# A change to a kernel

A Trainium2 kernel in raw Bass. Each change is traced through the code before it is run; then its result is given, and at the end why.

## The inputs

From the reference program:

~~~python
D_MODEL = 2048
BATCH = 1
SEQ = 256
DEPTH = 1
CONV_CH = 1024
CONV_K = 31
N_HEADS = 8
QK_NOPE = 128
QK_ROPE = 64
V_HEAD = 128
QK_HEAD = QK_NOPE + QK_ROPE
Q_LORA = 768
KV_LORA = 512
ATTN_CH = N_HEADS * V_HEAD
MIX_WIDTH = CONV_CH + ATTN_CH
IN_COLS = 2 * CONV_CH + Q_LORA + KV_LORA + QK_ROPE
ROPE_THETA = 10000.0
Q_BLOCK = 128
D_FF = ((8 * D_MODEL // 3 + 255) // 256) * 256
EPS = 1e-6
HEAD_DIM = 128
N_GDN_HEADS = 8
N_MOBA_HEADS = 8
GDN_WIDTH = N_GDN_HEADS * HEAD_DIM
MOBA_WIDTH = N_MOBA_HEADS * HEAD_DIM
MIX_WIDTH_2 = GDN_WIDTH + MOBA_WIDTH
IN_PROJ_WIDTH = 4 * GDN_WIDTH + 2 * N_GDN_HEADS + 3 * MOBA_WIDTH
GDN_CONV = 4
GDN_CHUNK = 64
MOBA_BLOCK = 256
MOBA_TOPK = 3
MOBA_Q_CHUNK = 64
REL_BUCKETS = 32
REL_MAX_DIST = 128
MEM_LEN = 256
N_XATTN_HEADS = 4
XATTN_WIDTH = N_XATTN_HEADS * HEAD_DIM
D_FF_2 = 5632
FFN_CONV = 3
NEG = -1e30
_drawn_inputs = setup_inputs
def setup_inputs(seed=0):
    out = dict(first_inputs(seed))
    for name, value in second_inputs(seed + 1).items():
        if name != "x":
            out[name + "_2"] = value
    return out
def setup_inputs(seed=0):
    import zlib
    import numpy as np
    out = dict(_drawn_inputs(seed))
    spreads = {}
    factors = {'conv_ln_b': 3.629,
     'mix_norm_g_2': 4.787,
     'gdn_norm_g_2': 8.0,
     'moba_norm_g_2': 23.018,
     'xattn_norm_g_2': 8.0,
     'mem_norm_g_2': 8.0,
     'ffn_norm_g_2': 6.32,
     'ffn_conv_b_2': 22.25,
     'final_norm_g_2': 8.026}
    for name, (base, spread) in spreads.items():
        noise = np.random.default_rng([zlib.crc32(name.encode()), seed]).standard_normal(out[name].shape)
        drawn = base * np.exp(spread * noise) if base else spread * noise
        out[name] = __import__('jax').numpy.asarray(drawn.astype(out[name].dtype))
    for name, factor in factors.items():
        out[name] = (out[name] * factor).astype(out[name].dtype)
    return out
~~~

## The kernel

This version passes the check below. Parts that the changes do not touch are left out, as marked.

~~~python
import math
from contextlib import ExitStack
import numpy as np
import concourse.bass as bass
from concourse import mybir
F32 = mybir.dt.float32
F32R = mybir.dt.float32r
I32 = mybir.dt.int32
ACT = mybir.ActivationFunctionType
ALU = mybir.AluOpType
AX = mybir.AxisListType
P = 128
T = 256
TT = T // P
D = 2048
DC = D // P
# ... lines 17 to 21 left out
CONV_K = 31
CC = 8
# ... lines 24 to 26 left out
MAX_DIST = 128
NEG = -1e30
# ... lines 29 to 35 stand in the diff
for _name, _n in [("pre_mix", 16), ("q_norm", 6), ("kv_norm", 4), ("conv_b", 8), ("conv_ln_g", 8),
                  ("conv_ln_b", 8), ("conv_out", 8), ("attn_out", 8), ("post_mix", 16), ("pre_ffn", 16),
# ... lines 38 to 75 left out
class Gemm:
    def __init__(self, name, turns, groups, x, scale=None):
        self.name, self.turns, self.groups, self.x, self.scale = name, turns, groups, x, scale
        self.tiles = sum(g["tiles"] for g in groups)
        self.banks = sum(len(g["at"]) for g in groups)
class Milestones:
    def __init__(self, sem, names):
        self.sem, self.names, self.n = sem, names, 0
    def reach(self, ins, name):
        assert self.names[self.n] == name, (self.names[self.n], name)
        self.n += 1
        ins.then_inc(self.sem, 1)
    def wait(self, eng, name):
        eng.wait_ge(self.sem, self.names.index(name) + 1)
class Chain:
    def __init__(self, sem):
        self.sem, self.n = sem, 0
    def step(self, ins):
        self.n += 1
        ins.then_inc(self.sem, 1)
    def sync(self, eng):
        eng.wait_ge(self.sem, self.n)
# ... lines 98 to 100 left out
def build(nc, A, out):
    with ExitStack() as ctx:
# ... lines 103 to 109 left out
        def sb(name, shape, dt=F32, at=None):
            return nc.alloc_sbuf_tensor_at(name, shape, dt, offset=at)
        top = [base]
        def room(nbytes):
            a = top[0]
            top[0] += (nbytes + 31) // 32 * 32
            assert top[0] <= nc.sbuf_usable_end, (top[0], nc.sbuf_usable_end)
            return a
        xt = sb("xt", [P, DC, T], F32, room(16 * KB))
        a_x2 = room(32 * KB)
        x2 = sb("x2", [P, DC, 2, T], F32R, a_x2)
        tx = sb("tx", [P, 32, T], F32, a_x2)
# ... lines 122 to 128 stand in the diff
        cols = sb("cols", [P, NCOL], F32, room(4 * NCOL))
        ident = sb("ident_s", [P, P], F32, room(4 * P))
# ... lines 131 to 133 left out
        up = sb("up", [P, 4, T], F32, room(4 * KB))
        rs_x = sb("rs_x", [P, T], F32, room(KB))
# ... lines 136 to 139 left out
        def col(name, k=0, n=1, rows=P):
            b, size = COLUMNS[name]
            return cols[0:rows, b + k:b + k + n]
        ps = ctx.enter_context(nc.psum_tensor("ps", [P, 8, W], F32))
        eps_c = col("eps")
        M1 = 0
        MEM = 57
        Z1 = 0
        U1, Q1, K1, V1, VN1, O1 = 27, 36, 48, 56, 64, 72
# ... lines 149 to 153 left out
        ZA, ZZ, BA, ZB = 0, 24, 32, 33
# ... lines 155 to 158 left out
        XK, XV, XVN, XQ, XO = 0, 4, 8, 12, 16
# ... lines 160 to 167 left out
        def w_cols(w, at, width):
            v = w.rearrange("(c p) n -> p c n", p=P)
            return lambda i, k0, kn: [(slice(0, kn), slice(0, width), v[:, k0:k0 + kn, at:at + width])]
        def w_loop(w, at, step=W):
            v = w.rearrange("(c p) n -> p c n", p=P)
            return lambda i, k0, kn: [(slice(0, kn), slice(0, W), v[:, k0:k0 + kn, bass.ds(i * step + at, W)])]
        def w_heads(w, per, h0, n, off, width):
            v = w.rearrange("(c p) (h d) -> p c h d", p=P, d=per)
            return lambda i, k0, kn: [
                (k, slice(0, n * width), v[:, k0 + k, h0:h0 + n, off:off + width]) for k in range(kn)]
        FULL = [0, 128, 256, 384]
        def group(src, tiles, kc=KC, at=FULL, banks=0, out=None, kind="z", parts=1):
            return dict(src=src, tiles=tiles, kc=kc, at=at, banks=banks, out=out, kind=kind, parts=parts)
        def group_of(g, j):
            for gr in g.groups:
                if gr["t"] <= j < gr["t"] + gr["tiles"]:
                    return gr, j - gr["t"]
        def gr_parts(g, j):
            return group_of(g, j)[0]["parts"]
        def x2c(k):
            return x2[:, k], x2[:, k, 0, :]
# ... lines 189 to 244 stand in the diff
            hidden += g.turns if g.name.startswith("ffn") else 0
        w_loaded = [sem(f"w_loaded{s}") for s in range(RAW)]
        hi_done = sem("hi_done")
        lo_done = sem("lo_done")
        products = sem("products")
        half_out = sem("half_out")
        bank_free = sem("bank_free")
        group_out = sem("group_out")
        gate_act = sem("gate_act")
        hid_hi = sem("hid_hi")
        hid_pre = sem("hid_pre")
# ... lines 256 to 273 stand in the diff
                return RAW
            ns = [g.tiles] + ([g.before.tiles] if g.before else [])
            return min(n - max(k for k in range(n) if k % RAW == j) + j for n in ns)
        def load(sp, g):
# ... lines 278 to 284 stand in the diff
                body(0)
# ... lines 286 to 326 stand in the diff
            e = g.e0 + gr["e"] + i * g.banks
            M = len(gr["at"])
            f = g.f0 + i
            kind = gr["kind"]
            if kind == "add":
                _, base_c, step = gr["out"]
# ... lines 333 to 335 left out
                    nc.vector.tensor_tensor(xc(m), xc(m), ps[:, gr["banks"] + m, T:2 * T], ALU.add)\
                        .then_inc(add_half, 1)
                a0 = g.a0 + gr["e"] + i * g.banks
                for m in range(M):
                    dve.wait_ge(add_half, a0 + m + 1)
                    nc.vector.tensor_tensor(xc(m), xc(m), half[:, m, :], ALU.add).then_inc(bank_free, 1)
# ... lines 342 to 351 left out
            for m in range(M):
                dve.wait_ge(half_out, e + m + 1)
                nc.vector.tensor_tensor(dst(m), half[:, m, :], ps[:, gr["banks"] + m, T:2 * T], ALU.add)\
# ... lines 355 to 360 stand in the diff
                    .then_inc(group_out, 1)
            elif kind == "gate":
                nc.vector.tensor_tensor(gate[:], gate[:], bc(rs_x, 4), ALU.mult).then_inc(hid_pre, 1)
            elif kind == "gate2":
                nc.vector.tensor_tensor(gate[:], gate[:], bc(rs_x, 4), ALU.mult).then_inc(group_out, 1)
                dve.wait_ge(group_out, g.g0 + 1 + i)
                first_w = COLUMNS["ffn_conv"][0]
                for s in range(FFN_K):
                    for m in range(4):
# ... lines 370 to 377 left out
                        else:
                            dve.wait_ge(tap_done, 4 * FFN_K - 1 + i * (4 * FFN_K - 1))
                            nc.vector.scalar_tensor_tensor(
# ... lines 381 to 392 stand in the diff
                                            chunk(h2[:, :, 0, :], m, 4, i).bitcast(F32),
                                            ALU.subtract).then_inc(hid_lo, 1)
        def chunk(where, first, step, i, n=None):
            if isinstance(i, int):
                c = first + i * step
                return where[:, c, :] if n is None else where[:, c:c + n, :]
            c = bass.ds(i * step + first, n or 1)
# ... lines 400 to 458 stand in the diff
                            ("ffn2", 4), ("final", 4)]:
            before = list(STATS.values())
            STATS[name] = (len(before), sum(p for _, _, p in before), parts)
        PREPS = {}
        for name, n, first in [("x", 16, 0), ("q", 6, 0), ("kv", 4, 6), ("conv", 8, 0), ("attn", 8, 8),
                               ("ffn", 16, 0), ("mix2", 16, 0), ("gdn", 8, 0), ("moba", 8, 8), ("mem", 16, 0),
                               ("xq", 16, 0), ("xo", 4, 0), ("ffn2", 16, 0)]:
# ... lines 466 to 472 left out
        st_done = sem("st_done")
# ... lines 474 to 492 left out
        def prep_act(act, name, src, gain, ready=None, square=None, after=None):
            off, n, first = PREPS[name]
            if after:
                act.wait_ge(products, AHEAD_P + G[after].p0 + G[after].turns * G[after].products)
            for c in range(n):
                if ready:
                    act.wait_ge(*ready(c))
                if gain is None:
                    ins = nc.scalar.activation(x2[:, first + c, 0, :], src(c), ACT.Copy)
                else:
                    ins = nc.scalar.activation(x2[:, first + c, 0, :], src(c), ACT.Copy,
                                               scale=gain(c))
                ins.then_inc(x_hi, 1)
                if square and (c % 4 == 3 or c == n - 1):
                    square_act(act, square, c // 4, src, c - c // 4 * 4 + 1)
        def prep_dve(dve, name, src, gain, square=None):
            off, n, first = PREPS[name]
            for c in range(n):
                dve.wait_ge(x_hi, off + c + 1)
                hi = x2[:, first + c, 0, :].bitcast(F32)
                if gain is None:
                    ins = nc.vector.tensor_tensor(x2[:, first + c, 1, :], src(c), hi, ALU.subtract)
                else:
                    ins = nc.vector.scalar_tensor_tensor(x2[:, first + c, 1, :], src(c), gain(c), hi,
                                                         ALU.mult, ALU.subtract)
                ins.then_inc(x_lo, 1)
                if square and (c % 4 == 3 or c == n - 1):
                    reduce_dve(dve, square, c // 4, c - c // 4 * 4 + 1)
        def square_act(act, name, k, src, n, ready=None):
            _, before, _ = STATS[name]
# ... lines 523 to 542 left out
        def sum_pe(pe, name):
            r, before, parts = STATS[name]
            if r:
                pe.wait_ge(st_done, r)
            pe.wait_ge(summed, before + parts)
            for k in range(parts):
                last = nc.tensor.matmul(ps[:, 7, 0:T], ones[:], ssq[:, k, :], start=(k == 0), stop=(k == parts - 1))
            last.then_inc(st_sum, 1)
# ... lines 551 to 562 left out
        def refine_dve(dve, name, n, dst):
            r = STATS[name][0]
            dve.wait_ge(st_sum, r + 1)
            nc.vector.tensor_scalar(st_v[:], ps[:, 7, 0:T], 1.0 / n, EPS, ALU.mult, ALU.add).then_inc(st_var, 1)
# ... lines 567 to 570 left out
            nc.vector.tensor_tensor(dst, st_v[:], st_y[:], ALU.mult).then_inc(st_done, 1)
            dve.wait_ge(st_done, r + 1)
# ... lines 573 to 587 left out
        rope_o = Milestones(sem("rope_o"), ["qs", "ks", "qc", "kc", "q", "k"])
# ... lines 589 to 614 left out
        def rope_tables_act(act):
            rope.wait(act, "s2")
            act.wait_ge(dve_chain.sem, 1)
            rope_s.reach(nc.scalar.activation(ar[:, SIN, :], tmp_r, ACT.Sin), "sin")
            rope_s.reach(nc.scalar.activation(ar[:, COS, :], tmp_c, ACT.Sin), "cos")
        def rope_pe(pe):
            pe.wait_ge(group_out, G["ukv"].g0)
            for c in range(4):
                nc.tensor.matmul(ps[:, 4 + c, 0:T], rope_m[:, 0, :], ar[:, Q1 + 8 + c, :], start=True, stop=True)
            for k in range(2):
                last = nc.tensor.matmul(ps[:, 4 + k, T:2 * T], rope_m[:, 1 + k, :], ar[:, Z1 + 26, :],
                                        start=True, stop=True)
            rope_t.reach(last, "rot")
        def rope_dve(dve):
# ... lines 629 to 632 left out
            rope_o.reach(nc.vector.tensor_tensor(ar[:, 12, :], ps[:, 5, T:2 * T], ar[:, SIN, :], ALU.mult), "ks")
            rope_o.reach(nc.vector.tensor_tensor(q, q, bc(ar[:, COS, :], 4), ALU.mult), "qc")
            rope_o.reach(nc.vector.tensor_tensor(ar[:, KPE, :], ps[:, 4, T:2 * T], ar[:, COS, :], ALU.mult), "kc")
            rope_o.wait(dve, "kc")
# ... lines 637 to 672 stand in the diff
                self.q, self.k, self.v, self.vn, self.dst = q, k, v, vn, dst
# ... lines 674 to 695 left out
        def attention_pe(pe, a, ready):
# ... lines 697 to 709 left out
            def scores(h):
# ... lines 711 to 715 left out
                bank = ps[:, 4 + n % 2, :]
# ... lines 717 to 824 left out
        SPREADS = {"moba": (0, 1), "l2": (4, 2), "gdn": (12, 1)}
# ... lines 826 to 976 left out
            gv.reach(nc.vector.tensor_tensor(v0, v0, t1, ALU.add), "sp")
# ... lines 978 to 1172 left out
        def _(sp):
            sp.dma_start(xt[:], A["xt"]).then_inc(xt_loaded, 16)
            sp.dma_start(cols[:], A["cols"]).then_inc(cols_loaded, 16)
# ... lines 1176 to 1178 left out
        def _(pool):
# ... lines 1180 to 1190 left out
            pool.dma_start(ar[:, MEM:MEM + DC, :], A["mem"]).then_inc(mem_in, 16)
            pool.wait_ge(out_ready, DC)
            pool.dma_start(out, tx[:, 0:DC, :]).then_inc(out_done, 16)
# ... lines 1194 to 1199 left out
        def root(act, name):
            root_act(act, name, norm(name)[0])
        def refine(dve, name):
            refine_dve(dve, name, *norm(name))
# ... lines 1204 to 1211 left out
        @block.scalar
# ... lines 1213 to 1220 stand in the diff
                    square_act(act, name, k, src, 4, ready)
            act.wait_ge(aux_loaded, 16 * N_AUX)
# ... lines 1223 to 1233 stand in the diff
            root(act, "q")
# ... lines 1235 to 1245 left out
            for c in range(CC):
                nc.scalar.activation(ar[:, Z1 + c, :], ar[:, Z1 + c, :], ACT.Silu, bias=col("conv_ln_b", c),
                                     scale=col("conv_ln_g", c)).then_inc(ln_out, 1)
# ... lines 1249 to 1255 left out
            ahead_("ffn")
# ... lines 1257 to 1278 stand in the diff
            attention_act(act, ATTN["moba"])
# ... lines 1280 to 1284 left out
            prep_act(act, "moba", moba_src, lambda c: col("moba_norm"), lambda c: (hn_used, 4))
# ... lines 1286 to 1317 stand in the diff
                    reduce_dve(dve, name, k, 4, src)
# ... lines 1319 to 1324 left out
            def add_norm(name, src, gain):
# ... lines 1326 to 1328 left out
                for c in range(DC):
                    nc.vector.scalar_tensor_tensor(xt[:, c, :], src(c), col(gain, c), xt[:, c, :],
                                                   ALU.mult, ALU.add).then_inc(x_added, 1)
            dve.sem_inc(bank_free, AHEAD_B)
            dve.wait_ge(aux_loaded, 16 * N_AUX)
# ... lines 1334 to 1344 stand in the diff
            refine(dve, "q")
# ... lines 1346 to 1349 left out
            run_("ukv", filler)
# ... lines 1351 to 1358 stand in the diff
            dve.wait_ge(st_root, r + 1)
            nc.vector.tensor_tensor(span(u_src, 0, CC), span(u_src, 0, CC), bc(st_y, CC), ALU.subtract)\
                .then_inc(st_done, 1)
            dve.wait_ge(st_done, r + 1)
# ... lines 1363 to 1373 left out
            run_("w_out")
# ... lines 1375 to 1395 stand in the diff
            rel_dve(dve)
# ... lines 1397 to 1409 left out
            prep_dve(dve, "moba", moba_src, lambda c: col("moba_norm"))
# ... lines 1411 to 1434 stand in the diff
                nc.vector.scalar_tensor_tensor(tx[:, c, :], xt[:, c, :], col("final", c), st_y[:],
                                               ALU.mult, ALU.mult).then_inc(out_ready, 1)
        @block.tensor
        def _(pe):
# ... lines 1439 to 1446 stand in the diff
            multiply(pe, G["uq"])
            multiply(pe, G["ukv"])
            pe.wait_ge(st_done, STATS["kv"][0] + 1)
            rope_pe(pe)
            attention_pe(pe, ATTN["latent"], [lambda e: e.wait_ge(*groups_out("ukv")()),
                                              lambda e: rope_o.wait(e, "k")])
            for name in ("mean", "ln", "conv", "attn"):
                if name == "mean":
                    pe.wait_ge(o_kept, H)
# ... lines 1456 to 1467 stand in the diff
            rel_pe(pe)
            attention_pe(pe, ATTN["moba"], [lambda e: e.wait_ge(*groups_out("qkv_b")())])
            pe.wait_ge(o_kept, 2 * H)
            pe.wait_ge(biased, 2 * H)
# ... lines 1472 to 1474 left out
            pe.wait_ge(hn_used, 12)
# ... lines 1476 to 1491 stand in the diff
       "w_xq_2", "w_xkv_2", "w_xo_2", "w_gate_2", "w_up_2", "w_down_2", "rel_bias_2"]
# ... lines 1493 to 1495 left out
def layout(inputs):
# ... lines 1497 to 1508 left out
    parts = {k: _chunks(a[v]) for k, v in vec.items()}
    parts["conv_w"] = taps(a["conv_w"][0])
# ... lines 1511 to 1516 left out
    for k, (_, n) in COLUMNS.items():
# ... lines 1518 to 1535 left out
~~~

## The check

Each version is built for the chip and then run in the instruction-level simulator with its race detector on. The run must end, and the outputs must be finite and agree with the reference within bounds. A version can fail by a data race, a semaphore race, a deadlock, NaN or inf, wrong values, a read of memory that it has not written, or a refusal by the build. The simulator fills memory that was never written with NaN and refuses most reads of bytes that still belong to an earlier tile.

## Change 1, to the kernel above

~~~diff
--- before.py
+++ after.py
@@ -29,7 +29,8 @@
 W = 512
 KC = 4
 RAW = 4
-HIS = 2
+HALF = 2
+HIS = 4
 KB = 1024
 COLUMNS = {}
 _at = 0
@@ -122,7 +123,7 @@
         a_raw = room(RAW * 8 * KB)
         w_raw = sb("w_raw", [P, RAW, KC, W], F32, a_raw)
         w_lo = sb("w_lo", [P, RAW, KC, W], F32R, a_raw)
-        w_hi = sb("w_hi", [P, HIS, KC, W], F32R, room(HIS * 8 * KB))
+        w_hi = sb("w_hi", [P, HIS, HALF, W], F32R, room(HIS * 4 * KB))
         a_ar = room(88 * KB)
         h2 = sb("h2", [P, FC, 2, T], F32R, a_ar)
         ar = sb("ar", [P, 88, T], F32, a_ar)
@@ -189,56 +190,62 @@
         def h2c(k):
             return h2[:, k], h2[:, k, 0, :]
         GEMMS = [
-            Gemm("conv_in", 4, [group(w_loop(A["w_in"], 0), 4, out=(ar, Z1, 4))], x2c, rs_x),
+            Gemm("conv_in", 1, [group(w_cols(A["w_in"], c, W), 4, banks=b, out=(ar, Z1 + c // P, 0))
+                                for b, c in ((0, 0), (4, 1024), (0, 512), (4, 1536))], x2c, rs_x),
             Gemm("latents", 1, [group(w_cols(A["w_in"], 2048, W), 4, out=(ar, Z1 + 16, 0)),
-                                group(w_cols(A["w_in"], 2560, W), 4, out=(ar, Z1 + 20, 0)),
+                                group(w_cols(A["w_in"], 2560, W), 4, banks=4, out=(ar, Z1 + 20, 0)),
                                 group(w_cols(A["w_in"], 3072, 320), 4, at=[0, 128, 192], out=(ar, Z1 + 24, 0))],
                  x2c, rs_x),
             Gemm("uq", 1, [group(w_heads(A["w_uq"], 192, 0, 4, 0, 128), 2, 3, out=(ar, Q1, 0), parts=3),
-                           group(w_heads(A["w_uq"], 192, 4, 4, 0, 128), 2, 3, out=(ar, Q1 + 4, 0), parts=3),
+                           group(w_heads(A["w_uq"], 192, 4, 4, 0, 128), 2, 3, banks=4, out=(ar, Q1 + 4, 0), parts=3),
                            group(w_heads(A["w_uq"], 192, 0, 8, 128, 64), 2, 3, out=(ar, Q1 + 8, 0), parts=3)], x2c, rs_x),
             Gemm("ukv", 1, [group(w_heads(A["w_ukv"], 256, 0, 4, 0, 128), 1, out=(ar, K1, 0), parts=4),
-                            group(w_heads(A["w_ukv"], 256, 4, 4, 0, 128), 1, out=(ar, K1 + 4, 0), parts=4),
+                            group(w_heads(A["w_ukv"], 256, 4, 4, 0, 128), 1, banks=4, out=(ar, K1 + 4, 0), parts=4),
                             group(w_heads(A["w_ukv"], 256, 0, 4, 128, 128), 1, out=(ar, V1, 0), parts=4),
-                            group(w_heads(A["w_ukv"], 256, 4, 4, 128, 128), 1, out=(ar, V1 + 4, 0), parts=4)],
+                            group(w_heads(A["w_ukv"], 256, 4, 4, 128, 128), 1, banks=4, out=(ar, V1 + 4, 0), parts=4)],
                  lambda k: x2c(6 + k), rs_kv),
-            Gemm("w_out", 4, [group(w_loop(A["w_out"], 0), 4, out=(ar, M1, 4), kind="sum")], x2c),
+            Gemm("w_out", 2, [group(w_loop(A["w_out"], 0 + b * P, 2 * W), 4, banks=b, out=(ar, M1 + b, 8), kind="sum")
+                        for b in (0, 4)], x2c),
             Gemm("ffn", 11, [group(w_loop(A["w_gate"], 0), 4, kind="gate"),
                              group(w_loop(A["w_up"], 0), 4, banks=4, kind="up")], x2c, rs_x),
             Gemm("down", 2, [group(w_loop(A["w_down"], 0, 1024), 11, out=(tx, 16, 8), kind="sum"),
-                             group(w_loop(A["w_down"], 512, 1024), 11, out=(tx, 20, 8), kind="sum")], h2c),
-            Gemm("qkv_a", 6, [group(w_loop(A["w_in_2"], 0), 4, out=(ar, ZA, 4))], x2c, rs_x),
+                             group(w_loop(A["w_down"], 512, 1024), 11, banks=4, out=(tx, 20, 8), kind="sum")], h2c),
+            Gemm("qkv_a", 3, [group(w_loop(A["w_in_2"], 0 + b * P, 2 * W), 4, banks=b, out=(ar, ZA + b, 8))
+                        for b in (0, 4)], x2c, rs_x),
             Gemm("z_ba", 1, [group(w_cols(A["w_in_2"], 3072, W), 4, out=(ar, ZZ, 0)),
-                             group(w_cols(A["w_in_2"], 3584, W), 4, out=(ar, ZZ + 4, 0)),
+                             group(w_cols(A["w_in_2"], 3584, W), 4, banks=4, out=(ar, ZZ + 4, 0)),
                              group(w_cols(A["w_in_2"], 4096, 128), 4, at=[0], out=(ar, BA, 0))], x2c, rs_x),
-            Gemm("qkv_b", 6, [group(w_loop(A["w_in_2"], 4112), 4, out=(ar, ZB, 4))], x2c, rs_x),
-            Gemm("w_out_2", 4, [group(w_loop(A["w_out_2"], 0), 4, out=(xt, 0, 4), kind="add")], x2c),
-            Gemm("xkv", 2, [group(w_loop(A["w_xkv_2"], 0), 4, out=(ar, XK, 4))], x2c, rs_x),
+            Gemm("qkv_b", 3, [group(w_loop(A["w_in_2"], 4112 + b * P, 2 * W), 4, banks=b, out=(ar, ZB + b, 8))
+                        for b in (0, 4)], x2c, rs_x),
+            Gemm("w_out_2", 2, [group(w_loop(A["w_out_2"], 0 + b * P, 2 * W), 4, banks=b, out=(xt, 0 + b, 8), kind="add")
+                        for b in (0, 4)], x2c),
+            Gemm("xkv", 1, [group(w_cols(A["w_xkv_2"], b * P, W), 4, banks=b, out=(ar, XK + b, 0)) for b in (0, 4)], x2c, rs_x),
             Gemm("xq", 1, [group(w_cols(A["w_xq_2"], 0, W), 4, out=(ar, XQ, 0))], x2c, rs_x),
-            Gemm("xo", 1, [group(w_cols(A["w_xo_2"], 512 * n, W), 1, out=(xt, 4 * n, 0), kind="add")
+            Gemm("xo", 1, [group(w_cols(A["w_xo_2"], 512 * n, W), 1, banks=4 * (n % 2), out=(xt, 4 * n, 0), kind="add")
                            for n in range(4)], x2c),
             Gemm("ffn_2", 11, [group(w_loop(A["w_gate_2"], 0), 4, kind="gate2"),
                                group(w_loop(A["w_up_2"], 0), 4, banks=4, kind="up")], x2c, rs_x),
             Gemm("down_2", 2, [group(w_loop(A["w_down_2"], 0, 1024), 11, out=(xt, 0, 8), kind="add"),
-                               group(w_loop(A["w_down_2"], 512, 1024), 11, out=(xt, 4, 8), kind="add")], h2c),
+                               group(w_loop(A["w_down_2"], 512, 1024), 11, banks=4, out=(xt, 4, 8), kind="add")], h2c),
         ]
         G = {g.name: g for g in GEMMS}
         tiles = prods = banks = groups = hidden = 0
         slots = [0] * RAW
         for n, g in enumerate(GEMMS):
             g.before = GEMMS[n - 1] if n else None
-            g.t0, g.p0, g.e0, g.g0, g.f0, g.slot0 = tiles, prods, banks, groups, hidden, list(slots)
+            g.u0, g.p0, g.e0, g.g0, g.f0, g.slot0 = tiles, prods, banks, groups, hidden, list(slots)
             at = bank = 0
-            g.per_tile = []
+            g.per_unit = []
             for k, gr in enumerate(g.groups):
                 gr["t"], gr["e"], gr["n"] = at, bank, k
                 at += gr["tiles"]
                 bank += len(gr["at"])
-                g.per_tile += [len(gr["at"])] * gr["tiles"]
-            g.products = sum(g.per_tile)
+                g.per_unit += [len(gr["at"])] * (2 * gr["tiles"])
+            g.units = 2 * g.tiles
+            g.products = sum(g.per_unit)
             g.slot_per = [sum(gr_parts(g, j) for j in range(g.tiles) if j % RAW == s) for s in range(RAW)]
             slots = [a + g.turns * b for a, b in zip(slots, g.slot_per)]
-            tiles += g.turns * g.tiles
+            tiles += g.turns * 2 * g.tiles
             prods += g.turns * g.products
             banks += g.turns * g.banks
             groups += g.turns * len([gr for gr in g.groups if gr["kind"] in ("z", "gate2")])
@@ -256,18 +263,18 @@
         hid_lo = sem("hid_lo")
         add_half = sem("add_half")
         tap_done = sem("tap_done")
-        AHEAD_P, AHEAD_B = RAW * 4, 8
+        AHEAD_P, AHEAD_B = 2 * RAW * 4, 8
         def landed(g, i, j):
             s = j % RAW
             n = sum(gr_parts(g, k) for k in range(j + 1) if k % RAW == s)
             return 16 * (g.slot0[s] + n) + i * (16 * g.slot_per[s])
-        def used(g, i, j, lag):
-            own = g.per_tile[:j]
-            if lag <= j:
-                back = sum(own[j - lag + 1:])
+        def used(g, i, u, lag):
+            own = g.per_unit[:u]
+            if lag <= u:
+                back = sum(own[u - lag + 1:])
             else:
-                tails = ([g.per_tile] if g.turns > 1 or not g.before else []) + ([g.before.per_tile] if g.before else [])
-                back = min(sum((t + own)[len(t) + j - lag + 1:]) for t in tails)
+                tails = ([g.per_unit] if g.turns > 1 or not g.before else []) + ([g.before.per_unit] if g.before else [])
+                back = min(sum((t + own)[len(t) + u - lag + 1:]) for t in tails)
             return AHEAD_P + g.p0 + sum(own) - back + i * g.products
         def slot_lag(g, j):
             if j >= RAW:
@@ -278,7 +285,7 @@
             def body(i):
                 for j in range(g.tiles):
                     gr, jj = group_of(g, j)
-                    sp.wait_ge(products, used(g, i, j, slot_lag(g, j)))
+                    sp.wait_ge(products, used(g, i, 2 * j, 2 * slot_lag(g, j) - 1))
                     for ks, cs, src in gr["src"](i, jj * gr["kc"], gr["kc"]):
                         sp.dma_start(w_raw[:, j % RAW, ks, cs], src).then_inc(w_loaded[j % RAW], 16)
             if g.turns == 1:
@@ -286,41 +293,47 @@
             else:
                 with sp.Fori(0, g.turns) as i:
                     body(i)
-        def slices(gr):
-            width = gr["at"][-1] + P
-            return slice(0, gr["kc"]), slice(0, width)
-        def split_act(act, g, i, j):
-            gr, _ = group_of(g, j)
-            ks, cs = slices(gr)
-            act.wait_ge(w_loaded[j % RAW], landed(g, i, j))
-            act.wait_ge(products, used(g, i, j, HIS))
-            nc.scalar.activation(w_hi[:, j % HIS, ks, cs], w_raw[:, j % RAW, ks, cs], ACT.Copy)\
+        def unit(g, u):
+            gr, _ = group_of(g, u // 2)
+            return gr, u // 2, slice(HALF * (u % 2), HALF if u % 2 == 0 else gr["kc"]), slice(0, gr["at"][-1] + P)
+        def split_act(act, g, i, u):
+            _, j, ks, cs = unit(g, u)
+            if u % 2 == 0:
+                act.wait_ge(w_loaded[j % RAW], landed(g, i, j))
+            act.wait_ge(products, used(g, i, u, HIS))
+            nc.scalar.activation(w_hi[:, u % HIS, 0:ks.stop - ks.start, cs], w_raw[:, j % RAW, ks, cs], ACT.Copy)\
                 .then_inc(hi_done, 1)
-        def split_dve(dve, g, i, j):
-            gr, _ = group_of(g, j)
-            ks, cs = slices(gr)
-            dve.wait_ge(hi_done, g.t0 + j + 1 + i * g.tiles)
+        def split_dve(dve, g, i, u):
+            _, j, ks, cs = unit(g, u)
+            dve.wait_ge(hi_done, g.u0 + u + 1 + i * g.units)
             nc.vector.tensor_tensor(w_lo[:, j % RAW, ks, cs], w_raw[:, j % RAW, ks, cs],
-                                    w_hi[:, j % HIS, ks, cs].bitcast(F32), ALU.subtract).then_inc(lo_done, 1)
+                                    w_hi[:, u % HIS, 0:ks.stop - ks.start, cs].bitcast(F32), ALU.subtract)\
+                .then_inc(lo_done, 1)
         def evict_act(act, g, i, gr):
             e = g.e0 + gr["e"] + i * g.banks
             M = len(gr["at"])
             act.wait_ge(bank_free, AHEAD_B + e)
-            last = AHEAD_P + g.p0 + sum(g.per_tile[:gr["t"] + gr["tiles"] - 1]) + i * g.products
+            last = AHEAD_P + g.p0 + sum(g.per_unit[:2 * (gr["t"] + gr["tiles"]) - 1]) + i * g.products
             for m in range(M):
                 act.wait_ge(products, last + m + 1)
                 nc.scalar.activation(half[:, m, :], ps[:, gr["banks"] + m, 0:T], ACT.Copy).then_inc(half_out, 1)
             f = g.f0 + i
+            yield
             if gr["kind"] == "gate":
+                yield
                 act.wait_ge(hid_pre, 3 * f + 1)
                 nc.scalar.activation(gate[:], gate[:], ACT.Silu).then_inc(gate_act, 1)
             if gr["kind"] == "gate2":
+                for _ in range(3):
+                    yield
                 act.wait_ge(hid_pre, 3 * f + 1)
                 for m in range(4):
                     nc.scalar.activation(gate[:, m, :], conv_y[:, m, :], ACT.Silu,
                                          bias=cols[:, bass.ds(i * 4 + (COLUMNS["ffn_conv_b"][0] + m), 1)])\
                         .then_inc(gate_act, 1)
             if gr["kind"] == "up":
+                yield
+                yield
                 act.wait_ge(hid_pre, 3 * f + 3)
                 nc.scalar.activation(h2[:, bass.ds(i * 4, 4), 0, :] if not isinstance(i, int) else h2[:, 4 * i:4 * i + 4, 0, :], up[:], ACT.Copy).then_inc(hid_hi, 1)
         def evict_dve(dve, g, i, gr):
@@ -355,6 +368,7 @@
                     .then_inc(bank_free, 1)
             if kind == "sum":
                 return
+            yield
             dve.wait_ge(bank_free, AHEAD_B + e + M)
             if kind == "z":
                 nc.vector.tensor_tensor(whole, whole, bc(g.scale, M), ALU.mult)\
@@ -381,12 +395,16 @@
                                 conv_y[:, m, s:T], gate[:, m, 0:T - s], w, conv_y[:, m, s:T], ALU.mult, ALU.add)\
                                 .then_inc(hid_pre, 1)
                     if s < FFN_K - 1:
+                        yield
                         dve.wait_ge(tap_done, 4 * (s + 1) + i * (4 * FFN_K - 1))
             elif kind == "up":
                 nc.vector.tensor_tensor(up[:], up[:], bc(rs_x, 4), ALU.mult).then_inc(hid_pre, 1)
+                yield
                 dve.wait_ge(hid_pre, 3 * f + 2)
                 dve.wait_ge(gate_act, f + 1 if g.name == "ffn" else g.f0 + 4 * i + 4)
                 nc.vector.tensor_tensor(up[:], up[:], gate[:], ALU.mult).then_inc(hid_pre, 1)
+                yield
+                yield
                 dve.wait_ge(hid_hi, f + 1)
                 for m in range(4):
                     nc.vector.tensor_tensor(chunk(h2[:, :, 1, :], m, 4, i), up[:, m, :],
@@ -400,59 +418,87 @@
             return where[:, c, :].rearrange("p a n -> p (a n)") if n is None else where[:, c, :]
         def bc(v, n):
             return (v if isinstance(v, bass.AP) else v[:]).unsqueeze(1).to_broadcast([P, n, T]) if n > 1 else (v if isinstance(v, bass.AP) else v[:]).unsqueeze(1)
-        def events(g):
-            ev = []
+        FIRST = 3
+        def finish(steps):
+            for _ in steps:
+                pass
+        def ahead(eng, split, evict, g):
+            for u in range(FIRST):
+                split(eng, g, 0, u)
+            if g.before:
+                finish(evict(eng, g.before, g.before.turns - 1, g.before.groups[-1]))
+            split(eng, g, 0, FIRST)
+        def turn(eng, split, evict, g, i, steps=None, first=0, filler=None, fill_from=0, at=None):
             for k, gr in enumerate(g.groups):
-                for j in range(gr["tiles"]):
-                    ev.append(("split", gr["t"] + j))
-                    if j == 0 and k > 0:
-                        ev.append(("evict", g.groups[k - 1]))
-            return ev
-        def ahead(eng, split, evict, g):
-            split(eng, g, 0, 0)
-            if g.before:
-                evict(eng, g.before, g.before.turns - 1, g.before.groups[-1])
-            split(eng, g, 0, 1)
-        def run(eng, split, evict, g, filler=None):
-            for what, arg in [x for x in events(g) if x not in (("split", 0), ("split", 1))]:
-                split(eng, g, 0, arg) if what == "split" else evict(eng, g, 0, arg)
-                if filler and what == "split":
-                    next(filler, None)
+                if k:
+                    steps = evict(eng, g, i, g.groups[k - 1])
+                for n in range(2 * gr["tiles"]):
+                    u = 2 * gr["t"] + n
+                    if u < first:
+                        continue
+                    split(eng, g, i, u)
+                    if n >= FIRST - 1 and steps:
+                        next(steps, None)
+                    if filler and k >= fill_from:
+                        next(filler, None)
+                    if at and at[0] == u:
+                        at[1]()
+                if steps:
+                    finish(steps)
+                steps = None
+        def run(eng, split, evict, g, filler=None, fill_from=0, at=None):
+            turn(eng, split, evict, g, 0, None, FIRST + 1, filler, fill_from, at)
             if g.turns > 1:
                 with eng.Fori(1, g.turns) as i:
-                    for what, arg in events(g):
-                        split(eng, g, i, arg) if what == "split" else evict(eng, g, i, arg)
-                        if arg == 0 and what == "split":
-                            evict(eng, g, i - 1, g.groups[-1])
-        def multiply(pe, g):
-            pe.wait_ge(bank_free, AHEAD_B + g.e0)
-            def body(i):
-                for gr in g.groups:
-                    for jj in range(gr["tiles"]):
-                        j = gr["t"] + jj
-                        final = jj == gr["tiles"] - 1
-                        pe.wait_ge(lo_done, g.t0 + j + 1 + i * g.tiles)
-                        pe.wait_ge(*g.needs((jj + 1) * gr["kc"]))
-                        if g.name.startswith("ffn") and gr["kind"] == "up" and jj == 0:
-                            pe.wait_ge(st_done, g.stat + 1)
-                        for m, c0 in enumerate(gr["at"]):
-                            if jj == 0 and (g.turns > 1 or gr["n"]):
-                                lag = 8 if g.name.startswith("ffn") else 4
+                    turn(eng, split, evict, g, i, evict(eng, g, i - 1, g.groups[-1]))
+        def multiply(pe, g, stat=None):
+            before = g.before.groups[-1] if g.before else None
+            kept = len(before["at"]) if before and before["banks"] != g.groups[0]["banks"] else 0
+            assert kept in (0, 4)
+            pe.wait_ge(bank_free, AHEAD_B + g.e0 - kept)
+            def body(i, first=0, last=g.units):
+                for u in range(first, last):
+                    gr, j, ks, _ = unit(g, u)
+                    n, jj = u - 2 * gr["t"], j - gr["t"]
+                    final = n == 2 * gr["tiles"] - 1
+                    pe.wait_ge(lo_done, g.u0 + u + 1 + i * g.units)
+                    pe.wait_ge(*g.needs(jj * gr["kc"] + ks.stop))
+                    if stat and isinstance(i, int) and gr["banks"] == 4 and n == 0:
+                        pe.wait_ge(st_done, STATS[stat][0] + 1)
+                    for m, c0 in enumerate(gr["at"]):
+                        if n == 0 and (g.turns > 1 or gr["n"] or kept):
+                            lag = bank_lag(g, gr, kept)
+                            if lag is not None:
                                 pe.wait_ge(bank_free, AHEAD_B + g.e0 + gr["e"] + m + 1 - lag + i * g.banks)
-                            bank = ps[:, gr["banks"] + m, :]
-                            for k in range(gr["kc"]):
-                                both, hi = g.x(jj * gr["kc"] + k)
-                                nc.tensor.matmul(bank, w_hi[:, j % HIS, k, c0:c0 + P],
-                                                 both.rearrange("p a n -> p (a n)"),
-                                                 start=(jj == 0 and k == 0), stop=False)
-                                last = nc.tensor.matmul(bank[:, T:2 * T], w_lo[:, j % RAW, k, c0:c0 + P], hi,
-                                                        start=False, stop=(final and k == gr["kc"] - 1))
-                            last.then_inc(products, 1)
-            if g.turns == 1:
+                        bank = ps[:, gr["banks"] + m, :]
+                        for k in range(ks.start, ks.stop):
+                            both, hi = g.x(jj * gr["kc"] + k)
+                            nc.tensor.matmul(bank, w_hi[:, u % HIS, k - ks.start, c0:c0 + P],
+                                             both.rearrange("p a n -> p (a n)"),
+                                             start=(n == 0 and k == 0), stop=False)
+                            ins = nc.tensor.matmul(bank[:, T:2 * T], w_lo[:, j % RAW, k, c0:c0 + P], hi,
+                                                   start=False, stop=(final and k == ks.stop - 1))
+                        ins.then_inc(products, 1)
+            if stat:
+                body(0, 0, FIRST + 1)
+                sum_pe(pe, stat)
+                body(0, FIRST + 1)
+                if g.turns > 1:
+                    with pe.Fori(1, g.turns) as i:
+                        body(i)
+            elif g.turns == 1:
                 body(0)
             else:
                 with pe.Fori(0, g.turns) as i:
                     body(i)
+        def bank_lag(g, gr, kept):
+            order = ([x for x in g.groups] if g.turns > 1 else []) + g.groups[:gr["n"]]
+            lag = 0
+            for x in reversed(order):
+                lag += len(x["at"])
+                if x["banks"] == gr["banks"]:
+                    return lag
+            return lag + kept if kept and gr["banks"] != g.groups[0]["banks"] else None
         STATS = {}
         for name, parts in [("x", 4), ("q", 2), ("kv", 1), ("mean", 2), ("ln", 2), ("conv", 2), ("attn", 2),
                             ("mix", 4), ("ffn", 4), ("ff", 4), ("mix2", 4), ("mem", 4), ("xq", 4),
@@ -637,36 +683,31 @@
             rope_o.reach(nc.vector.tensor_tensor(q, q, ar[:, 8:12, :], ALU.add), "q")
             rope_o.reach(nc.vector.tensor_tensor(ar[:, KPE, :], ar[:, KPE, :], ar[:, 12, :], ALU.add), "k")
         u_sig, u_done, tap1 = sem("u_sig"), sem("u_done"), sem("tap1")
-        def glu_act(act):
+        def glu_act(act, k):
             g = G["conv_in"]
-            for k in range(2):
-                act.wait_ge(group_out, g.g0 + 3 + k)
-                v = ar[:, Z1 + 8 + 4 * k:Z1 + 12 + 4 * k, :]
-                nc.scalar.activation(v, v, ACT.Sigmoid).then_inc(u_sig, 1)
+            act.wait_ge(group_out, g.g0 + 2 * k + 2)
+            v = ar[:, Z1 + 8 + 4 * k:Z1 + 12 + 4 * k, :]
+            nc.scalar.activation(v, v, ACT.Sigmoid).then_inc(u_sig, 1)
+            yield
         def conv_steps(dve):
             for k in range(2):
                 dve.wait_ge(u_sig, k + 1)
-                v = slice(4 * k, 4 * k + 4)
                 nc.vector.tensor_tensor(ar[:, U1 + 4 * k:U1 + 4 * k + 4, :], ar[:, Z1 + 4 * k:Z1 + 4 * k + 4, :],
                                         ar[:, Z1 + 8 + 4 * k:Z1 + 12 + 4 * k, :], ALU.mult).then_inc(u_done, 1)
-            dve.wait_ge(u_done, 2)
-            yield
-            for s in range(CONV_K):
-                if s:
-                    dve.wait_ge(tap1, CC * s)
-                for c in range(CC):
-                    y, u = ar[:, Z1 + c, :], ar[:, U1 + c, :]
-                    w = col("conv_w", c * CONV_K + CONV_K - 1 - s)
-                    if s == 0:
-                        nc.vector.tensor_scalar(y, u, w, col("conv_b", c), ALU.mult, ALU.add).then_inc(tap1, 1)
-                    else:
-                        nc.vector.scalar_tensor_tensor(y[:, s:T], u[:, 0:T - s], w, y[:, s:T],
-                                                       ALU.mult, ALU.add).then_inc(tap1, 1)
-                if s % 2:
+                dve.wait_ge(u_done, k + 1)
+                yield
+                for s in range(CONV_K):
+                    if s:
+                        dve.wait_ge(tap1, 4 * (k * CONV_K + s))
+                    for c in range(4 * k, 4 * k + 4):
+                        y, u = ar[:, Z1 + c, :], ar[:, U1 + c, :]
+                        w = col("conv_w", c * CONV_K + CONV_K - 1 - s)
+                        if s == 0:
+                            nc.vector.tensor_scalar(y, u, w, col("conv_b", c), ALU.mult, ALU.add).then_inc(tap1, 1)
+                        else:
+                            nc.vector.scalar_tensor_tensor(y[:, s:T], u[:, 0:T - s], w, y[:, s:T],
+                                                           ALU.mult, ALU.add).then_inc(tap1, 1)
                     yield
-                else:
-                    if s % 3:
-                        yield
         class Attention:
             def __init__(self, name, first, heads, q, k, v, vn, dst, scale, s_buf, pt_buf, widths, bias, pe=None):
                 self.name, self.first, self.heads = name, first, heads
@@ -1213,8 +1254,9 @@
         def _(act):
             def ahead_(name):
                 ahead(act, split_act, evict_act, G[name])
-            def run_(name, filler=None):
-                run(act, split_act, evict_act, G[name], filler)
+            def run_(name, filler=None, fill_from=0, stat=None):
+                run(act, split_act, evict_act, G[name], filler, fill_from,
+                    stat and (FIRST + 2, lambda: root(act, stat)))
             def squares_(name, src, ready=None):
                 n = STATS[name][2]
                 for k in range(n):
@@ -1223,11 +1265,10 @@
             act.wait_ge(cols_loaded, 16)
             ahead_("conv_in")
             prep_act(act, "x", xs, gain_of("pre_mix"), lambda c: (xt_loaded, 16), "x")
-            root(act, "x")
-            run_("conv_in")
+            run_("conv_in", glu_act(act, 0), 3, stat="x")
             rope_tables_act(act)
             ahead_("latents")
-            glu_act(act)
+            finish(glu_act(act, 1))
             run_("latents")
             ahead_("uq")
             prep_act(act, "q", q_src, gain_of("q_norm"), groups_out("latents"), "q", "latents")
@@ -1257,22 +1298,19 @@
             squares_("mix", mix_out, banks_out("w_out"))
             root(act, "mix")
             prep_act(act, "ffn", xs, gain_of("pre_ffn"), lambda c: (x_added, c + 1), "ffn", "w_out")
-            root(act, "ffn")
-            run_("ffn")
+            run_("ffn", stat="ffn")
             ahead_("down")
             run_("down")
             ahead_("qkv_a")
             squares_("ff", ff_out, banks_out("down"))
             root(act, "ff")
             prep_act(act, "mix2", xs, gain_of("mix2"), lambda c: (x_added, DC + c + 1), "mix2", "ffn")
-            root(act, "mix2")
-            run_("qkv_a")
+            run_("qkv_a", stat="mix2")
             ahead_("z_ba")
             act.wait_ge(*groups_out("qkv_a")())
             filler = gconv_act(act)
             run_("z_ba", filler)
-            for _ in filler:
-                pass
+            finish(filler)
             ahead_("qkv_b")
             run_("qkv_b")
             ahead_("w_out_2")
@@ -1286,32 +1324,30 @@
             run_("w_out_2")
             ahead_("xkv")
             prep_act(act, "mem", mem_src, gain_of("mem"), lambda c: (mem_in, 16), "mem", "w_out_2")
-            root(act, "mem")
-            run_("xkv")
+            run_("xkv", stat="mem")
             ahead_("xq")
             prep_act(act, "xq", xs, gain_of("xattn"), banks_out("w_out_2"), "xq", "xkv")
-            root(act, "xq")
-            run_("xq")
+            run_("xq", stat="xq")
             ahead_("xo")
             attention_act(act, ATTN["cross"])
             prep_act(act, "xo", xo_src, None, lambda c: (o_kept, 2 * H + c + 1), None, "xq")
             run_("xo")
             ahead_("ffn_2")
             prep_act(act, "ffn2", xs, gain_of("ffn2"), banks_out("xo"), "ffn2", "xo")
-            root(act, "ffn2")
-            run_("ffn_2")
+            run_("ffn_2", stat="ffn2")
             ahead_("down_2")
             run_("down_2")
             g = G["down_2"]
-            evict_act(act, g, g.turns - 1, g.groups[-1])
+            finish(evict_act(act, g, g.turns - 1, g.groups[-1]))
             squares_("final", xs, banks_out("down_2"))
             root(act, "final")
         @block.vector
         def _(dve):
             def ahead_(name):
                 ahead(dve, split_dve, evict_dve, G[name])
-            def run_(name, filler=None):
-                run(dve, split_dve, evict_dve, G[name], filler)
+            def run_(name, filler=None, fill_from=0, stat=None):
+                run(dve, split_dve, evict_dve, G[name], filler, fill_from,
+                    stat and (FIRST + 2, lambda: refine(dve, stat)))
             def reduces_(name, src=None):
                 n = STATS[name][2]
                 for k in range(n):
@@ -1334,11 +1370,10 @@
             dve.wait_ge(cols_loaded, 16)
             ahead_("conv_in")
             prep_dve(dve, "x", xs, gain_of("pre_mix"), "x")
-            refine(dve, "x")
+            filler = conv_steps(dve)
+            run_("conv_in", filler, 3, stat="x")
             rope_tables_dve(dve)
-            run_("conv_in")
             ahead_("latents")
-            filler = conv_steps(dve)
             run_("latents", filler)
             ahead_("uq")
             prep_dve(dve, "q", q_src, gain_of("q_norm"), "q")
@@ -1351,8 +1386,7 @@
             ahead_("w_out")
             rope_dve(dve)
             attention_dve(dve, ATTN["latent"])
-            for _ in filler:
-                pass
+            finish(filler)
             dve.wait_ge(tap1, CC * CONV_K)
             reduces_("mean", u_src)
             r = STATS["mean"][0]
@@ -1375,21 +1409,18 @@
             ahead_("ffn")
             add_norm("mix", mix_out, "post_mix")
             prep_dve(dve, "ffn", xs, gain_of("pre_ffn"), "ffn")
-            refine(dve, "ffn")
-            run_("ffn")
+            run_("ffn", stat="ffn")
             ahead_("down")
             run_("down")
             ahead_("qkv_a")
             add_norm("ff", ff_out, "post_ffn")
             prep_dve(dve, "mix2", xs, gain_of("mix2"), "mix2")
-            refine(dve, "mix2")
-            run_("qkv_a")
+            run_("qkv_a", stat="mix2")
             ahead_("z_ba")
             dve.wait_ge(*groups_out("qkv_a")())
             filler = gconv_dve(dve)
             run_("z_ba", filler)
-            for _ in filler:
-                pass
+            finish(filler)
             ahead_("qkv_b")
             run_("qkv_b")
             ahead_("w_out_2")
@@ -1411,24 +1442,21 @@
             run_("w_out_2")
             ahead_("xkv")
             prep_dve(dve, "mem", mem_src, gain_of("mem"), "mem")
-            refine(dve, "mem")
-            run_("xkv")
+            run_("xkv", stat="mem")
             ahead_("xq")
             prep_dve(dve, "xq", xs, gain_of("xattn"), "xq")
-            refine(dve, "xq")
-            run_("xq")
+            run_("xq", stat="xq")
             ahead_("xo")
             attention_dve(dve, ATTN["cross"])
             prep_dve(dve, "xo", xo_src, None)
             run_("xo")
             ahead_("ffn_2")
             prep_dve(dve, "ffn2", xs, gain_of("ffn2"), "ffn2")
-            refine(dve, "ffn2")
-            run_("ffn_2")
+            run_("ffn_2", stat="ffn2")
             ahead_("down_2")
             run_("down_2")
             g = G["down_2"]
-            evict_dve(dve, g, g.turns - 1, g.groups[-1])
+            finish(evict_dve(dve, g, g.turns - 1, g.groups[-1]))
             reduces_("final")
             refine(dve, "final")
             for c in range(DC):
@@ -1439,8 +1467,7 @@
             pe.sem_inc(products, AHEAD_P)
             pe.wait_ge(start_p, 3)
             pe.wait_ge(aux_loaded, 16 * N_AUX)
-            sum_pe(pe, "x")
-            multiply(pe, G["conv_in"])
+            multiply(pe, G["conv_in"], "x")
             multiply(pe, G["latents"])
             sum_pe(pe, "q")
             sum_pe(pe, "kv")
@@ -1456,12 +1483,10 @@
                 sum_pe(pe, name)
             multiply(pe, G["w_out"])
             sum_pe(pe, "mix")
-            sum_pe(pe, "ffn")
-            multiply(pe, G["ffn"])
+            multiply(pe, G["ffn"], "ffn")
             multiply(pe, G["down"])
             sum_pe(pe, "ff")
-            sum_pe(pe, "mix2")
-            multiply(pe, G["qkv_a"])
+            multiply(pe, G["qkv_a"], "mix2")
             multiply(pe, G["z_ba"])
             multiply(pe, G["qkv_b"])
             pe.wait_ge(st_done, STATS["mix2"][0] + 1)
@@ -1476,16 +1501,13 @@
             gdn_pe(pe)
             headnorm_pe(pe, "gdn", 8, 0, ar[0:16, RQK, :])
             multiply(pe, G["w_out_2"])
-            sum_pe(pe, "mem")
-            multiply(pe, G["xkv"])
-            sum_pe(pe, "xq")
-            multiply(pe, G["xq"])
+            multiply(pe, G["xkv"], "mem")
+            multiply(pe, G["xq"], "xq")
             pe.wait_ge(st_done, STATS["xq"][0] + 1)
             attention_pe(pe, ATTN["cross"], [lambda e: e.wait_ge(*groups_out("xq")())])
             multiply(pe, G["xo"])
             pe.wait_ge(o_kept, 2 * H + XH)
-            sum_pe(pe, "ffn2")
-            multiply(pe, G["ffn_2"])
+            multiply(pe, G["ffn_2"], "ffn2")
             multiply(pe, G["down_2"])
             sum_pe(pe, "final")
 _IN = ["positions", "w_in", "w_uq", "w_ukv", "w_out", "w_gate", "w_up", "w_down", "w_in_2", "w_out_2",
~~~

### Trace

1. The diff, in order.
 - Constants: `HIS` 2 to 4, new `HALF = 2`. `w_hi` becomes [P, 4, 2, W].
 - `GEMMS`: many groups move to `banks=4`, alternating 0/4. `conv_in`, `w_out`, `qkv_a`, `qkv_b`, `w_out_2` and `xkv` get two or four groups.
 - Counters: `t0`/`per_tile` become `u0`/`per_unit`; `AHEAD_P` becomes 32; `used`, `load`, `split_*` count half tiles.
 - `evict_act`, `evict_dve` become generators.
 - `ahead`, `turn`, `run`, `multiply`, `bank_lag`: new schedule, bank waits and a `sum_pe` inside `multiply`.
 - `glu_act`, `conv_steps`: two halves, as fillers.
 - The engine blocks: `root`/`refine` move into `run_` at unit 5, and `rope_tables_dve` moves after `conv_in`.

2. Space. `w_hi` was 2·8 KiB and is now 4·4 KiB, the same 16 KiB. Nothing grows.

3. Are the `w_hi` and `w_raw` slots reused safely? `used(g,i,u,lag)` with `lag <= u` gives the sum of `own[:u-lag+1]`, which is all products through unit u−lag. For `HIS = 4`, u=4 waits for unit 0 and u=7 for unit 3, the former users of `u % 4`. The load of tile j=4 uses u=8, lag 2·4−1=7, hence unit 1, the second half of tile 0. At u=0 of `conv_in`, `back` is at most 7·4=28, below the 32 that `pe.sem_inc(products, AHEAD_P)` gives. For kc=3 the halves are 0:2 and 2:3. These counts hold.

4. Does the moved `sum_pe` deadlock? PE runs units 0 to 3, then `sum_pe`. ACT and DVE run splits 0 to 3, the prep, then 4 and 5, then `at = (5, ...)`. Split 5 needs the products of unit 1, which PE issues before `sum_pe`. `refine` then waits on `st_sum`, which PE reaches once `summed` is up, and `root` on `st_var`, which `refine` raises. After that PE needs `lo_done` for unit 4, already done. No cycle. `rs_x` is needed first when group 0 is evicted, after unit 5 (or after the first turn's later splits), so it is written by then.

5. Is bank 7 free for that `sum_pe`? With `kept = 4`, `multiply` waits only for `AHEAD_B + g.e0 - 4`, so the previous last group may still sit in banks 4 to 7. But `sum_pe` waits for `summed`, whose DVE reductions follow `ahead`, where that group is evicted. For kind "add" DVE waits on `add_half`, so its PSUM reads are complete; for "z" it waits on `bank_free`. Overwriting bank 7 afterwards is held by `if stat and isinstance(i, int) and gr["banks"] == 4 and n == 0: pe.wait_ge(st_done, ...)`. `xq` has no bank-4 group, and its following line waits on `st_done`. Closed.

6. `bank_lag`. `latents`: kept=4, group 1 (banks 4) returns 4+4=8, so it waits e0+4+m+1−8 = e0−4+m+1, the eviction of the same bank of `conv_in`'s last group. Group 2 (banks 0) has lag 8, against group 0. `qkv_b` follows `z_ba`, which ends in banks 0; kept=0, so it waits for e0 in full. `w_out`, turn 0, group 1: lag 8, e0−4+m+1, again the right bank. Closed inside the GEMMs.

7. Fillers. `glu_act(act, 0)` at group 3 waits for `g0 + 2`; group 1 is evicted and finished during group 2. It produces Z1+8..11, which group 1 wrote, and DVE waits `u_sig >= 1` in the same group. The second half is started in `latents`, after `finish(glu_act(act, 1))` on ACT, which waits for `g0+4`, raised by DVE in `ahead_("latents")`. `tap1` counts 4·(k·31+s), ending at 248 = `CC * CONV_K`. Closed.

8. Generator steps for `ffn`. In the `up` group ACT does the half copies at step 1, idles at 2, and does Silu at 3; DVE multiplies by `rs_x` at step 2. Each ACT wait has its DVE producer at an earlier or equal step, and `gate2` likewise has taps at steps 2 to 4 against ACT at 5. No cycle.

9. What other PE code uses banks 4 to 7 on its own, now that GEMMs end there? `rope_pe` writes `ps[:, 4 + c, 0:T]` for c=0..3 and `ps[:, 4 + k, T:2 * T]`, with the single wait `pe.wait_ge(group_out, G["ukv"].g0)`. `g0` counts "z" groups before `ukv`, so this says that `uq` is finished and nothing about `ukv`. PE's order is `multiply(pe, G["ukv"])`, `pe.wait_ge(st_done, STATS["kv"][0] + 1)`, `rope_pe(pe)`.
 Before the change every `ukv` group was in banks 0 to 3. Now the fourth, `w_heads(A["w_ukv"], 256, 4, 4, 128, 128)`, has `banks=4` and out `V1 + 4`.

10. Is its eviction ordered before `rope_pe` by something else? It is `g.before.groups[-1]` of `w_out`, so ACT and DVE evict it in `ahead_("w_out")`, after three splits of `w_out`. ACT reads `ps[:, 4 + m, 0:T]` after `products` reaches `last + m + 1`; DVE then reads `ps[:, 4 + m, T:2*T]` and raises `bank_free`.
 PE's waits after the last product of `ukv` are `st_done` for "kv" and `group_out >= ukv.g0`. The kv statistic scales `ukv` through `rs_kv`, and the first three `ukv` evictions already need it; neither wait counts the fourth eviction. The bank waits of `w_out` come later on PE, as does `groups_out("ukv")` in `attention_pe`.
 So the rope matmuls with `start=True` on banks 4 to 7 are unordered with ACT's and DVE's reads of those banks. PE can issue them right behind the last `ukv` product, while ACT still has 4 copies to make. The Trainium skill's PSUM page says that TensorE writing a bank and quadrant another engine reads is a collision and that the hardware does not arbitrate. The overwrite would also spoil V of heads 4 to 7.

11. Some of the remaining places. `attention_pe` for "moba" and "cross" takes a ready wait on the group outputs; `rel_pe`'s lines are left out. These do not alter step 10.

12. Forecast. Steps 2 to 8 show no deadlock, space or count fault. Step 10 is present on every schedule as an unordered PSUM access: PE's rope writes against the eviction of the last `ukv` group. The race detector should report it before the spoiled values reach the comparison.

Verdict before the run: it fails with a data race (chance of passing: 4 in 100).

### Result

The version failed with a data race.

~~~text
PsumBankConflict: PSUM bank conflict (core 0): Activation READ(ps) and the earlier PE WRITE(ps) both use PSUM bank 4, partitions 0-31, and nothing orders them: the earlier instruction is PE instruction #1148 and engine Activation is only synchronized with PE instructions through #1131.
Prior Instruction I-9161 :  PE Matmult out=[dt.float32@ps_set+2304:[[4096, 128], [1, 256]]] in=[dt.float32@ar_56_set+6656:[[22528, 128], [1, 256]], dt.float32@rope_s_69_set+128:[[384, 128], [1, 128]]] start_tensor_calc=True stop_tensor_calc=True tile_size=(128, 128) tile_position=(0, 0) 
Current Instruction I-1447 : ACT Activation wait:S[products]>=325 out=[dt.float32@half_60_set:[[1024, 128], [1, 256]]] in=[dt.float32@ps_set+2048:[[4096, 128], [1, 256]], 0, 1, 0] func=ActivationFunctionType.Copy  update:S[half_out]++1
~~~

## Trying a fix

Steps 9 and 10 found it. Activation I-1447, `S[products]>=325`, is the first `half` copy of the last `ukv` group in bank 4; PE Matmult I-9161, #1148, is the rope write there. PE must wait for that eviction; `rel_pe` after `qkv_b` likely needs the same wait.

~~~diff
--- before.py
+++ after.py
@@ -666,4 +666,5 @@
         def rope_pe(pe):
             pe.wait_ge(group_out, G["ukv"].g0)
+            pe.wait_ge(bank_free, AHEAD_B + G["ukv"].e0 + G["ukv"].banks)
             for c in range(4):
                 nc.tensor.matmul(ps[:, 4 + c, 0:T], rope_m[:, 0, :], ar[:, Q1 + 8 + c, :], start=True, stop=True)
@@ -1491,4 +1492,5 @@
             multiply(pe, G["qkv_b"])
             pe.wait_ge(st_done, STATS["mix2"][0] + 1)
+            pe.wait_ge(bank_free, AHEAD_B + G["w_out_2"].e0)
             rel_pe(pe)
             attention_pe(pe, ATTN["moba"], [lambda e: e.wait_ge(*groups_out("qkv_b")())])
~~~

The final `bank_free` of `ukv`, count 63, follows ACT's copy through `half_out` and DVE's own read. DVE raises it in `ahead_("w_out")`, before `rope_dve`, and the splits ahead of it need only products already issued, so no cycle arises. The `qkv_b` wait is met in `ahead_("w_out_2")`, before `rel_dve`. The remaining risk is a hidden fault in left-out code after this point: other users of banks 4 to 7, or a buffer the slower conv filler still holds. Chance of passing: 77 in 100.

The patched version passed the check.

The run confirms that the `bank_free` wait before the rope matmuls cures the race; the patched version was not run on a chip. It gives up the overlap of those matmuls with the last `ukv` eviction and keeps the new schedule. The wait before `rel_pe` is a guess at left-out lines, as "likely" in the cause admits. No run tested it alone, so it is not proven and may be more order than needed.

## Why change 1 failed

The deciding rule comes from the message and the Trainium skill's PSUM page: two engines on one bank and quadrant must be ordered, whatever the columns. Before the change every `ukv` group sat in banks 0 to 3, away from rope's banks 4 to 7. A chip can be harmed too where the accesses overlap in time, with a collision error and wrong reads (not run).

The trace in hindsight. The forecast was right; steps 9 and 10 decided it. Step 7 is false if its "second half" means that of `conv_steps`: the first half yields 32 times and DVE resumes it only 8 times in `conv_in` and 20 in `latents`, so the second half starts later; the order it needs still holds. Step 5 closes kinds "add" and "z" but does not test "sum", which `w_out` and `down` use. Step 11 rested on the left-out `rel_pe` lines and passed over `qkv_b`'s last group, now in `banks=4`. The patched version leaves the rest of the schedule untouched, so its pass settles the other doubts for the simulator, but not whether `rel_pe` needed its wait.

To carry over. When a change moves matmul output groups to other PSUM banks, list every other TensorE write to those banks that follows, and check that it is ordered after the eviction of the last moved group by both engines that read it, by its own wait or by an earlier one.
